# A change to a kernel

A Trainium2 kernel in Tile for eight cores. Each change is traced through the code before it is run; then its result is given, and at the end why.

## The reference

~~~python
import math
import jax, jax.numpy as jnp
from jax import lax
import numpy as np
D_MODEL = 1024
BATCH = 1
SEQ = 256
DEPTH = 1
POOL_WIDTH = D_MODEL // 2
POOL_WINDOWS = (2, 4, 8, 16)
N_POOL_GROUPS = 4
POOL_GROUP = POOL_WIDTH // N_POOL_GROUPS
HEAD_DIM = 64
N_Q_HEADS = (D_MODEL // 2) // HEAD_DIM
N_KV_HEADS = N_Q_HEADS // 4
Q_PER_KV = N_Q_HEADS // N_KV_HEADS
ATTN_WIDTH = N_Q_HEADS * HEAD_DIM
KV_WIDTH = N_KV_HEADS * HEAD_DIM
WINDOW = 128
BLOCK = 128
N_BUCKETS = 32
MAX_DISTANCE = 128
N_EXPERTS = 32
TOP_K = 4
D_FF = D_MODEL
SWIGLU_LIMIT = 7.0
SWIGLU_ALPHA = 1.702
RMS_EPS = 1e-5
IN_WIDTH = POOL_WIDTH + ATTN_WIDTH + 2 * KV_WIDTH + 2 * D_MODEL
SPLITS = (POOL_WIDTH,
          POOL_WIDTH + ATTN_WIDTH,
          POOL_WIDTH + ATTN_WIDTH + KV_WIDTH,
          POOL_WIDTH + ATTN_WIDTH + 2 * KV_WIDTH,
          POOL_WIDTH + ATTN_WIDTH + 2 * KV_WIDTH + D_MODEL)
kernel_name = "hybrid_pool_swa_sink_moe"
def rmsnorm(x, g):
    xf = x.astype(jnp.float32)
    y = xf * lax.rsqrt(jnp.mean(xf * xf, axis=-1, keepdims=True) + RMS_EPS)
    return (y * g.astype(jnp.float32)).astype(x.dtype)
def t5_bucket(dist):
    max_exact = N_BUCKETS // 2
    d = np.maximum(dist, 1).astype(np.float32)
    large = max_exact + (np.log(d / max_exact) / math.log(MAX_DISTANCE / max_exact)
                         * (N_BUCKETS - max_exact)).astype(np.int32)
    large = np.minimum(large, N_BUCKETS - 1)
    return np.where(dist < max_exact, dist, large).astype(np.int32)
def multiscale_pool(u, pool_w, pool_scale):
    B, S, _ = u.shape
    ug = u.reshape(B, S, N_POOL_GROUPS, POOL_GROUP).astype(jnp.float32)
    cs = jnp.cumsum(ug, axis=1)
    cs0 = jnp.pad(cs, ((0, 0), (1, 0), (0, 0), (0, 0)))
    pos = jnp.arange(1, S + 1, dtype=jnp.float32)
    means = []
    for g, w in enumerate(POOL_WINDOWS):
        lo = jnp.pad(cs0[:, :S + 1 - w, g], ((0, 0), (w - 1, 0), (0, 0)))
        cnt = jnp.minimum(pos, float(w))[None, :, None]
        means.append((cs[:, :, g] - lo) / cnt)
    z = (jnp.stack(means, axis=2) - ug).astype(u.dtype)
    z = jnp.einsum('bsgc,gcd->bsgd', z, pool_w)
    return z.reshape(B, S, POOL_WIDTH) * pool_scale
def sliding_window_attention(q, k, v, sinks, rel_bias):
    B, S, _ = q.shape
    nb = S // BLOCK
    qb = q.reshape(B, nb, BLOCK, N_KV_HEADS, Q_PER_KV, HEAD_DIM)
    k4 = k.reshape(B, S, N_KV_HEADS, HEAD_DIM)
    v4 = v.reshape(B, S, N_KV_HEADS, HEAD_DIM)
    pad = ((0, 0), (BLOCK, 0), (0, 0), (0, 0))
    kp, vp = jnp.pad(k4, pad), jnp.pad(v4, pad)
    blk = (B, nb, BLOCK, N_KV_HEADS, HEAD_DIM)
    kb = jnp.concatenate([kp[:, :S].reshape(blk), k4.reshape(blk)], axis=2)
    vb = jnp.concatenate([vp[:, :S].reshape(blk), v4.reshape(blk)], axis=2)
    qi = np.arange(BLOCK)[:, None]
    kj = np.arange(2 * BLOCK)[None, :]
    dist = BLOCK + qi - kj
    in_band = (dist >= 0) & (dist < WINDOW)
    bucket = t5_bucket(np.clip(dist, 0, None))
    bias = jnp.transpose(rel_bias[bucket].astype(jnp.float32), (2, 0, 1))
    bias = bias.reshape(N_KV_HEADS, Q_PER_KV, BLOCK, 2 * BLOCK)
    kpos = (np.arange(nb)[:, None, None] - 1) * BLOCK + kj[None]
    mask = in_band[None] & (kpos >= 0)
    scores = jnp.einsum('bnqhgd,bnkhd->bnhgqk', qb, kb,
                        preferred_element_type=jnp.float32) * (HEAD_DIM ** -0.5)
    scores = jnp.where(mask[None, :, None, None], scores + bias[None, None], -1e30)
    sink = jnp.broadcast_to(sinks.astype(jnp.float32).reshape(1, 1, N_KV_HEADS, Q_PER_KV, 1, 1),
                            scores.shape[:-1] + (1,))
    probs = jax.nn.softmax(jnp.concatenate([scores, sink], axis=-1), axis=-1)[..., :-1]
    out = jnp.einsum('bnhgqk,bnkhd->bnqhgd', probs.astype(v.dtype), vb)
    return out.reshape(B, S, ATTN_WIDTH)
def clamped_swiglu(hu):
    glu, lin = hu[..., ::2], hu[..., 1::2]
    glu = jnp.minimum(glu, SWIGLU_LIMIT)
    lin = jnp.clip(lin, -SWIGLU_LIMIT, SWIGLU_LIMIT)
    return glu * jax.nn.sigmoid(SWIGLU_ALPHA * glu) * (lin + 1.0)
def moe(h, w_router, b_router, w_up, b_up, w_down, b_down):
    B, S, D = h.shape
    t = h.reshape(-1, D)
    logits = (t @ w_router + b_router).astype(jnp.float32)
    top_vals, top_idx = lax.top_k(logits, TOP_K)
    top_w = jax.nn.softmax(top_vals, axis=-1)
    gates = jnp.einsum('tk,tke->te', top_w, jax.nn.one_hot(top_idx, N_EXPERTS, dtype=jnp.float32))
    out = jnp.zeros((t.shape[0], D), jnp.float32)
    for e in range(N_EXPERTS):
        act = clamped_swiglu(t @ w_up[e] + b_up[e])
        out = out + gates[:, e:e + 1] * (act @ w_down[e] + b_down[e]).astype(jnp.float32)
    return out.astype(h.dtype).reshape(B, S, D)
def setup_float32(seed: int = 0) -> dict:
    key = jax.random.key(0)
    ks = jax.random.split(key, 20)
    f32 = jnp.float32
    n = lambda k, shape, s: jax.random.normal(k, shape, f32) * s
    return {
        "x": n(ks[0], (BATCH, SEQ, D_MODEL), 1.0),
        "norm1_g": 1.0 + n(ks[1], (DEPTH, D_MODEL), 0.02),
        "w_in": n(ks[2], (DEPTH, D_MODEL, IN_WIDTH), D_MODEL ** -0.5),
        "pool_w": n(ks[3], (DEPTH, N_POOL_GROUPS, POOL_GROUP, POOL_GROUP), POOL_GROUP ** -0.5),
        "pool_scale": 1.0 + n(ks[4], (DEPTH, POOL_WIDTH), 0.02),
        "w_pool_proj": n(ks[5], (DEPTH, POOL_WIDTH, D_MODEL), POOL_WIDTH ** -0.5),
        "sinks": n(ks[6], (DEPTH, N_Q_HEADS), 1.0),
        "w_attn_proj": n(ks[7], (DEPTH, ATTN_WIDTH, D_MODEL), ATTN_WIDTH ** -0.5),
        "w_out": n(ks[8], (DEPTH, D_MODEL, D_MODEL), D_MODEL ** -0.5),
        "norm2_g": 1.0 + n(ks[9], (DEPTH, D_MODEL), 0.02),
        "w_router": n(ks[10], (DEPTH, D_MODEL, N_EXPERTS), D_MODEL ** -0.5),
        "b_router": n(ks[11], (DEPTH, N_EXPERTS), 0.01),
        "w_up": n(ks[12], (DEPTH, N_EXPERTS, D_MODEL, 2 * D_FF), D_MODEL ** -0.5),
        "b_up": n(ks[13], (DEPTH, N_EXPERTS, 2 * D_FF), 0.01),
        "w_down": n(ks[14], (DEPTH, N_EXPERTS, D_FF, D_MODEL), D_FF ** -0.5),
        "b_down": n(ks[15], (DEPTH, N_EXPERTS, D_MODEL), 0.01),
        "rel_bias": n(ks[16], (N_BUCKETS, N_Q_HEADS), 0.5),
        "final_g": 1.0 + n(ks[17], (D_MODEL,), 0.02),
    }
def reference_float32(x, norm1_g, w_in, pool_w, pool_scale, w_pool_proj, sinks, w_attn_proj, w_out,
              norm2_g, w_router, b_router, w_up, b_up, w_down, b_down, rel_bias, final_g):
    for l in range(DEPTH):
        h = rmsnorm(x, norm1_g[l])
        u, q, k, v, g_pool, g_attn = jnp.split(h @ w_in[l], SPLITS, axis=-1)
        y_pool = multiscale_pool(u, pool_w[l], pool_scale[l]) @ w_pool_proj[l]
        y_attn = sliding_window_attention(q, k, v, sinks[l], rel_bias) @ w_attn_proj[l]
        mixed = jax.nn.sigmoid(g_pool) * y_pool + jax.nn.sigmoid(g_attn) * y_attn
        x = x + mixed @ w_out[l]
        x = x + moe(rmsnorm(x, norm2_g[l]), w_router[l], b_router[l], w_up[l], b_up[l],
                    w_down[l], b_down[l])
    return rmsnorm(x, final_g)
_drawn_inputs = setup_float32
def setup_float32(seed=0):
    import zlib
    import numpy as np
    out = dict(_drawn_inputs(seed))
    spreads = {}
    factors = {'sinks': 2.829, 'b_up': 8.0, 'b_down': 8.0, 'final_g': 2.871}
    for name, (base, spread) in spreads.items():
        noise = np.random.default_rng([zlib.crc32(name.encode()), seed]).standard_normal(out[name].shape)
        drawn = base * np.exp(spread * noise) if base else spread * noise
        out[name] = __import__('jax').numpy.asarray(drawn.astype(out[name].dtype))
    for name, factor in factors.items():
        out[name] = (out[name] * factor).astype(out[name].dtype)
    return out
def setup_inputs():
    return {k: jnp.asarray(v).astype(jnp.bfloat16) for k, v in setup_float32(0).items()}
def reference(**inputs):
    out = reference_float32(**{k: v.astype(jnp.float32) for k, v in inputs.items()})
    return jax.tree.map(lambda v: v.astype(jnp.bfloat16), out)
~~~

## The kernel

This version passes the check below. Lines that stand in the diff are not repeated here, as marked.

~~~python
import math
import numpy as np
import ml_dtypes
from concourse import mybir, bass
G8 = [list(range(8))]
C = ("core_a", "core_b", "hbm")
AF = mybir.ActivationFunctionType
OP = mybir.AluOpType
BF = mybir.dt.bfloat16
F32 = mybir.dt.float32
AX = mybir.AxisListType
def input_shard_spec():
    return {
        "w_up": (None, C, None, None),
        "w_down": (None, C, None, None),
        "b_up": (None, C, None),
        "b_down": (None, C, None),
        "w_attn_proj": (None, None, C),
        "w_pool_proj": (None, None, C),
        "w_out": (None, C, None),
    }
def t5_bucket(dist):
    d = np.maximum(dist, 1).astype(np.float32)
    large = 16 + (np.log(d / 16) / math.log(128 / 16) * 16).astype(np.int32)
    large = np.minimum(large, 31)
    return np.where(dist < 16, dist, large).astype(np.int32)
def constants():
    onehot = np.zeros((33, 384), np.float32)
    for i in range(384):
        if 128 <= i <= 255:
            onehot[t5_bucket(np.array([255 - i]))[0], i] = 1.0
        else:
            onehot[32, i] = 1.0
    band = np.zeros((4, 256, 256), np.float32)
    for g, w in enumerate((2, 4, 8, 16)):
        for s in range(256):
            lo = max(0, s - w + 1)
# ... lines 38 to 50 stand in the diff
    sb = tc.alloc_tile_pool(name="sb", bufs=1)
    wpool = tc.alloc_tile_pool(name="wp", bufs=8)
    wk = tc.alloc_tile_pool(name="wk", bufs=2)
    ps = tc.alloc_tile_pool(name="ps", bufs=4, space=bass.MemoryType.PSUM)
    tags = ["bk", "acc"]
    def bank(shape, dt=F32):
# ... lines 57 to 76 stand in the diff
        t = st([128, 128], BF, name)
        nc.gpsimd.affine_select(t[:], ones[:], pattern, op, 0.0, base=base, channel_multiplier=mul)
        return t[:]
    mhalf = st([128, 1], F32, "mhalf")
    nc.gpsimd.memset(mhalf[:], -0.5)
# ... lines 82 to 89 stand in the diff
    nc.sync.dma_start(out=wA[:, :, 0:64], in_=wv[:, :, bass.ds(pid * 64 + 512, 64)])
    nc.sync.dma_start(out=wA[:, :, 64:128], in_=wv[:, :, bass.ds((pid // 4) * 64 + 1024, 64)])
    nc.sync.dma_start(out=wA[:, :, 128:192], in_=wv[:, :, bass.ds((pid // 4) * 64 + 1152, 64)])
    nc.sync.dma_start(out=wA[:, :, 192:256], in_=wv[:, :, bass.ds(pid * 64, 64)])
    rows = st([12, 128], BF, "rows")
    nc.scalar.dma_start(out=rows[0:8, :], in_=ins["norm1_g"][0].rearrange("(j p) -> j p", p=128))
    nc.scalar.dma_start(out=rows[8:12, :], in_=ins["pool_scale"][0].rearrange("(g d) -> g d", d=128))
# ... lines 97 to 103 stand in the diff
    wo = st([128, 1024], BF, "wo")
# ... lines 105 to 111 stand in the diff
    stream = []
    def piece(out_, in_):
        d = nc.sync.dma_start(out=out_, in_=in_)
        depth = 3 if len(stream) < 12 else 4
        if len(stream) >= depth:
            tc.add_manual_dep(d.ins, stream[-depth].ins.name, mybir.DependencyInfo(mybir.DependencyClass.Sync, mybir.DependencyReason.DATA), reason="throttle")
        stream.append(d)
# ... lines 119 to 125 stand in the diff
            nc.sync.dma_start(out=pw[:], in_=ins["pool_w"][0].rearrange("g (p k) d -> (g p) k d", k=4))
        if n == 4:
            nc.sync.dma_start(out=wpp[:], in_=ins["w_pool_proj"][0].rearrange("(g d) f -> d g f", d=128))
        if n == 5:
# ... lines 130 to 146 stand in the diff
                after(4 * h + k + 1)
            halves.append(t)
        wu.append(halves)
    def load_down(e):
        t = wpool.tile([128, 8, 1024], BF, name="w", tag="w")
        wdv = wd_d[e].rearrange("(j p) f -> p j f", p=128)
        for k in range(4):
            if e == 3 and k == 3:
                for q in range(2):
                    js = slice(4 * q, 4 * q + 4)
                    piece(t[:, js, 768:1024], wdv[:, js, 768:1024])
            elif e < 3:
                for q in range(2):
                    piece(t[:, 2 * k + q, :], wdv[:, 2 * k + q, :])
            else:
# ... lines 162 to 168 stand in the diff
    load_up(3)
# ... lines 170 to 176 stand in the diff
    iota1t = st([128, 2, 64], BF, "iota1")
    nc.gpsimd.iota(iota1t[:], [[0, 2], [1, 64]], base=1, channel_multiplier=0, allow_small_or_imprecise_dtypes=True)
    iota1 = iota1t[:].rearrange("p a b -> p (a b)")
    identf = st([128, 128], F32, "identf")
    nc.gpsimd.tensor_copy(identf[:], ident)
    quad = st([128, 4, 32], F32, "quad")
    nc.gpsimd.tensor_add(quad[:, 0, :], identf[:, 0:32], identf[:, 32:64])
    nc.gpsimd.tensor_add(quad[:, 1, :], identf[:, 64:96], identf[:, 96:128])
    nc.gpsimd.tensor_add(quad[:, 0, :], quad[:, 0, :], quad[:, 1, :])
    for c in range(1, 4):
        nc.gpsimd.tensor_copy(quad[:, c, :], quad[:, 0, :])
    sel = st([4, 4, 128], BF, "sel")
    nc.gpsimd.tensor_copy(sel[:], ident[0:4, 0:4].unsqueeze(2).to_broadcast([4, 4, 128]))
    sel2 = st([4, 4, 128], BF, "sel2")
# ... lines 191 to 206 stand in the diff
    ssq = st([128, 2], F32, "ssq")
    xn = st([128, 2, 1024], BF, "xn")
    rs1 = st([128, 2], F32, "rs1")
    hT = st([128, 8, 256], BF, "hT")
    cols = st([128, 12], BF, "cols")
    tp = bank([128, 12], BF)
    nc.tensor.transpose(tp[:], rows[:], ident[0:12, 0:12])
    nc.vector.tensor_copy(cols[:], tp[:])
    g1, psc = cols[:, 0:8], cols[:, 8:12]
    for b in range(2):
        nc.scalar.activation(xn[:, b, :], xs[:, b, :], AF.Square, accum_out=ssq[:, b : b + 1])
        nc.vector.tensor_scalar(rs1[:, b : b + 1], ssq[:, b : b + 1], 1.0 / 1024, 1e-5, OP.mult, OP.add)
        nc.gpsimd.tensor_tensor(rs1[:, b : b + 1], rs1[:, b : b + 1], mhalf[:], OP.pow)
        nc.vector.tensor_scalar(xn[:, b, :], xs[:, b, :], rs1[:, b : b + 1], None, OP.mult)
        tp = bank([128, 8, 128], BF)
        for j in range(8):
            nc.tensor.transpose(tp[:, j, :], xn[:, b, j * 128 : (j + 1) * 128], ident)
        nc.vector.tensor_tensor(hT[:, :, b * 128 : (b + 1) * 128], tp[:], g1.unsqueeze(2).to_broadcast([128, 8, 128]), OP.mult)
    qk = st([64, 2, 256], BF, "qk")
    qp = bank([64, 2, 256])
    for i in range(2):
        for j in range(8):
            nc.tensor.matmul(qp[:, i, :], wA[:, j, i * 64 : i * 64 + 64], hT[:, j, :], start=(j == 0), stop=(j == 7))
    nc.vector.tensor_scalar(qk[:, 0, :], qp[:, 0, :], 0.125, None, OP.mult)
    nc.scalar.copy(qk[:, 1, :], qp[:, 1, :])
    vu = st([128, 2, 128], BF, "vu")
    vp = bank([128, 2, 128])
    for b in range(2):
        for j in range(8):
# ... lines 236 to 242 stand in the diff
    nc.vector.tensor_reduce(nmx[:, 0:1], sp[:, 0:129], AX.X, OP.max, negate=True)
    nc.vector.tensor_reduce(nmx[:, 1:2], sp[:, 129:386], AX.X, OP.max, negate=True)
    pe = st([128, 386], BF, "pe")
    den = st([128, 2], F32, "den")
    nc.scalar.activation(pe[:, 0:129], sp[:, 0:129], AF.Exp, bias=nmx[:, 0:1], accum_out=den[:, 0:1])
    nc.scalar.activation(pe[:, 129:386], sp[:, 129:386], AF.Exp, bias=nmx[:, 1:2], accum_out=den[:, 1:2])
    rden = st([128, 2], F32, "rden")
    nc.vector.reciprocal(rden[:], den[:])
    pn = st([128, 3, 128], BF, "pn")
    nc.vector.tensor_scalar(pn[:, 0, :], pe[:, 0:128], rden[:, 0:1], None, OP.mult)
    nc.vector.tensor_scalar(pn[:, 1:3, :].rearrange("p a b -> p (a b)"), pe[:, 129:385], rden[:, 1:2], None, OP.mult)
    tp = bank([128, 3, 128], BF)
    for i in range(3):
        nc.tensor.transpose(tp[:, i, :], pn[:, i, :], ident)
# ... lines 257 to 264 stand in the diff
    azs = st([128, 256], BF, "azs")
    nc.vector.tensor_copy(azs[:], az[:])
    G1 = st([128, 8, 256], BF, "G1")
    def exchange(stream, dst, src, **kw):
        with tc.collective(replica_groups=G8, shared_outs=[dst], sems=1, stream=stream) as cc:
            (r,) = cc.sems
            inc = cc.remote_dma_broadcast_einops(dst, src, remote_sem=r, **kw)
            cc.wait_inc(r, inc, acquire=[dst])
    exchange("s0", G1[:], azs[:], repeat="R p f -> S p R f")
    th = st([128, 2, 256], F32, "th")
    gp = bank([128, 2, 256])
    for i in range(2):
        for j in range(8):
            nc.tensor.matmul(gp[:, i, :], wG[:, j, i * 128 : i * 128 + 128], hT[:, j, :], start=(j == 0), stop=(j == 7))
    nc.scalar.activation(th[:], gp[:], AF.Tanh, scale=0.5)
    tp = bank([128, 4, 128], BF)
    for k in range(4):
        nc.tensor.transpose(tp[:, k, :], pw[:, k, :], ident)
    pwT = st([128, 128, 4], BF, "pwT")
    for k in range(4):
        nc.vector.tensor_tensor(pwT[:, :, k].rearrange("d (g p) -> d g p", g=4), tp[:, k, :].rearrange("d (g p) -> d g p", g=4), psc.unsqueeze(2).to_broadcast([128, 4, 32]), OP.mult)
    M = st([128, 8, 128], BF, "M")
    for h in range(2):
        mp = bank([128, 4, 128])
        for k in range(4):
            c = 4 * h + k
            nc.tensor.matmul(mp[64:128, k, :], pwT[:, c * 16 : c * 16 + 16, :].rearrange("d p k -> d (p k)"), wpp[:, c // 2, :], start=True, stop=True)
        nc.scalar.copy(M[64:128, 4 * h : 4 * h + 4, :], mp[64:128])
    ya = bank([128, 256])
    yp = bank([128, 256])
    for c in range(8):
        nc.tensor.matmul(ya[:], wap[:, c, :], G1[0:64, c, :], start=(c == 0), stop=(c == 7))
        nc.tensor.matmul(yp[:], M[64:128, c, :], G1[64:128, c, :], start=(c == 0), stop=(c == 7))
    m1 = st([128, 256], F32, "m1")
    m2 = st([128, 256], F32, "m2")
    mx = st([128, 256], BF, "mx")
    nc.vector.scalar_tensor_tensor(m1[:], th[:, 0, :], 1.0, yp[:], OP.add, OP.mult)
# ... lines 302 to 309 stand in the diff
    bu = st([4, 2048], BF, "bu")
    bd = st([4, 1024], BF, "bd")
    nc.gpsimd.dma_start(out=bu[:], in_=ins["b_up"][0])
    nc.gpsimd.dma_start(out=bd[:], in_=ins["b_down"][0])
    wpart = st([128, 4, 2, 256], BF, "wpart")
    for a in range(2):
        for n in range(2):
            pb = bank([128, 512])
            nc.tensor.matmul(pb[:], mx[:, a * 128 : a * 128 + 128], wo[:, n * 512 : (n + 1) * 512], start=True, stop=True)
            if n == 0:
                nc.vector.tensor_scalar(wpart[:, 0:2, a, :], pb[:].rearrange("p (c f) -> p c f", c=2), 0.5, None, OP.mult)
            else:
                nc.scalar.mul(wpart[:, 2:4, a, :], pb[:].rearrange("p (c f) -> p c f", c=2), 0.5)
    RSP = "R (S q) c a f -> S (c a q) R f"
    def reduce_scatter(src, dst, extra, extra_ident):
        exchange("s1", dst[:], src[:], rearrange=RSP, sizes=dict(q=16))
        acc = bank([128, 256])
        nc.tensor.matmul(acc[:], extra_ident, extra, start=True, stop=False)
        for r in range(8):
            nc.tensor.matmul(acc[:], ident, dst[:, r, :], start=False, stop=(r == 7))
        return acc
    def norm_scale(acc, name):
        sq = st([128, 256], BF, name + "_sq")
        s = st([128, 1], F32, name + "_s")
        nc.scalar.activation(sq[:], acc, AF.Square, accum_out=s[:])
        tot = bank([128, 1])
        nc.tensor.matmul(tot[:], quad[:].rearrange("p c f -> p (c f)"), s[:], start=True, stop=True)
        r = st([128, 1], F32, name + "_r")
        nc.vector.tensor_scalar(r[:], tot[:], 1.0 / 1024, 1e-5, OP.mult, OP.add)
        nc.gpsimd.tensor_tensor(r[:], r[:], mhalf[:], OP.pow)
        return r
    R1 = st([128, 8, 256], BF, "R1")
    acc = reduce_scatter(wpart, R1, xo[:], ident)
    x2 = st([128, 256], F32, "x2")
    nc.vector.tensor_copy(x2[:], acc[:])
    r2 = norm_scale(acc[:], "n2")
    h2 = st([128, 256], F32, "h2")
    nc.vector.scalar_tensor_tensor(h2[:], x2[:], r2[:], gain2[:], OP.mult, OP.mult)
    h2b = st([128, 256], BF, "h2b")
    nc.vector.tensor_copy(h2b[:], h2[:])
    t2 = st([128, 4, 2, 256], BF, "t2")
    exchange("s2", t2[:], h2b[:], repeat="R (c a q) f -> S (R q) c a f", sizes=dict(a=2, c=4))
    wrf = st([128, 8, 32], F32, "wrf")
    nc.gpsimd.tensor_copy(wrf[:], wr[:])
    tpf = bank([128, 2, 128])
    for k in range(2):
        nc.tensor.transpose(tpf[:, k, :], h2[:, k * 128 : (k + 1) * 128], identf[:])
    h2T = st([128, 2, 128], F32, "h2T")
    nc.vector.tensor_copy(h2T[:], tpf[:])
    lp = bank([32, 32])
    for j in range(8):
        nc.tensor.matmul(lp[:], h2T[:, j % 2, (j // 2) * 32 : (j // 2) * 32 + 32], wrf[:, j, :], start=(j == 0), stop=(j == 7))
    lg = st([32, 32], F32, "lg")
    nc.vector.tensor_add(lg[:], lp[:], br[:])
    top = st([32, 8], F32, "top")
    nc.vector.max(top[:], lg[:])
    ntop = st([32, 1], F32, "ntop")
    nc.vector.tensor_scalar(ntop[:], top[:, 0:1], -1.0, None, OP.mult)
    ex = st([32, 32], F32, "ex")
    nc.scalar.activation(ex[:], lg[:], AF.Exp, bias=ntop[:])
    gs = st([32, 32], F32, "gs")
    gsum = st([32, 1], F32, "gsum")
    nc.vector.scalar_tensor_tensor(gs[:], lg[:], top[:, 3:4], ex[:], OP.is_ge, OP.mult, accum_out=gsum[:])
    grc = st([32, 1], F32, "grc")
    nc.vector.reciprocal(grc[:], gsum[:])
    gsb = st([32, 32], F32, "gsb")
    nc.vector.tensor_scalar(gsb[:], gs[:], grc[:], 0.5, OP.mult, OP.mult)
    gt = st([128, 2, 4], F32, "gt")
    exchange("s3", gt[:], gsb[:], rearrange="R (a q) (S e) -> S (R q) a e", sizes=dict(a=2, e=4))
    m = st([128, 2, 4], BF, "m")
    nc.vector.tensor_scalar(m[:], gt[:], 0.0, None, OP.is_gt)
    pp = bank([128, 2, 4])
    for a in range(2):
        nc.tensor.matmul(pp[:, a, :], (strict if a == 0 else incl), m[:, 0, :], start=True, stop=False)
        nc.tensor.matmul(pp[:, a, :], strict, m[:, 1, :], start=False, stop=True)
    pos = st([128, 2, 4], F32, "pos")
    nc.vector.scalar_tensor_tensor(pos[:], pp[:], 1.0, m[:], OP.add, OP.mult)
    cb = bank([1, 4])
    for a in range(2):
        nc.tensor.matmul(cb[:], ones[:, 0:1], m[:, a, :], start=(a == 0), stop=(a == 1))
    most = st([1, 1], mybir.dt.int32, "most")
    nc.vector.tensor_reduce(most[:], cb[:], AX.X, OP.max)
    P = st([128, 4, 2, 64], BF, "P")
    PG = st([128, 4, 2, 128], BF, "PG")
    S = st([128, 4, 2, 128], BF, "S")
    for e in range(4):
        for a in range(2):
            nc.vector.tensor_scalar(P[:, e, a, :], iota1[:, 0:64], pos[:, a, e : e + 1], None, OP.is_equal)
    for e in range(4):
# ... lines 399 to 405 stand in the diff
        gb = bank([128, 8, 64])
        for j in range(8):
            for a in range(2):
                nc.tensor.matmul(gb[:, j, :], t2[:, j // 2, a, j % 2 * 128 : j % 2 * 128 + 128], onehot[:, a, :], start=(a == 0), stop=(a == 1))
# ... lines 410 to 416 stand in the diff
        bks = [bank([128, 512]) for _ in range(2)]
        def mm(j, k):
            for h in range(2):
                cs = slice((2 * k + h) * 512, (2 * k + h + 1) * 512)
                o = bks[k][64 * h : 64 * h + 64, :]
                if j < 0:
                    nc.tensor.matmul(o, sel[:, e, 0:64], bu[:, cs], start=True, stop=False, skip_group_check=True)
                else:
                    nc.tensor.matmul(o, xg[:, j, :], w[j // 4][:, j % 4, cs], start=False, stop=(j == 7), skip_group_check=True)
        for j in range(-1, 8):
            if load and j in (0, 4):
                load(j)
            for k in range(2):
                mm(j, k)
        for k in range(2):
            b_ = bks[k]
            nc.vector.tensor_scalar(g[:, k, :], b_[:, 0::2], 7.0, None, OP.min)
            nc.scalar.activation(t[:, k, :], g[:, k, :], AF.Tanh, scale=0.851)
            nc.vector.tensor_scalar(l[:, k, :], b_[:, 1::2], 7.0, -7.0, OP.min, OP.max)
            nc.vector.scalar_tensor_tensor(l[:, k, :], l[:, k, :], 1.0, g[:, k, :], OP.add, OP.mult)
# ... lines 437 to 443 stand in the diff
                nc.tensor.transpose(tps[:, 2 * k + i, :], act[:, k, i * 128 : (i + 1) * 128], ident)
        nc.scalar.copy(actT[:].rearrange("p (k h i) s -> p k i h s", k=2, h=2), tps[:].rearrange("p (k i) (h s) -> p k i h s", k=2, h=2))
        return actT
    def down(e, act, w, dst, qs):
        b_ = bank([128, 4, 128])
        def mm(lhsT, r, **kw):
            for h in range(2):
                nc.tensor.matmul(b_[64 * h : 64 * h + 64, qs, :], lhsT, r.rearrange("p (q h i) -> p q h i", q=4, h=2)[:, qs, h, :], skip_group_check=True, **kw)
        mm(sel2[:, e, 0:64], bd[:, :], start=True, stop=False)
        for j in range(8):
            mm(act[:, j, :], w[:, j, :], start=False, stop=(j == 7))
# ... lines 455 to 462 stand in the diff
        for a in range(2):
            nc.tensor.transpose(tb[:, a, :], src[:, a, :], ident)
        nc.scalar.copy(dst, tb[:])
    acts = [up(0, gather(P[:, 0]), wu[0])]
    acts.append(up(1, gather(P[:, 1]), wu[1]))
    for e in range(4):
        spread(S[:, e], PG[:, e])
    down(0, flip(acts[0]), wd[0], Y[:, 0], ALL)
    scatter(S[:, 0], Y[:, 0], ALL, start=True)
    ow = wpool.tile([128, 4, 2048], BF, name="w", tag="w")
    owd = ow[:].rearrange("p a f -> p (a f)").rearrange("p (j f) -> p j f", j=8)
    count = nc.values_load(most[0:1, 0:1], min_val=0, max_val=256)
    with tc.If(count > 64, preferred_fallthrough_block=False):
        for e in range(4):
            pr = wk.tile([128, 2], F32, name="pr")
            nc.vector.tensor_copy(pr[:], pos[:, :, e])
            def reload(j):
                nc.gpsimd.dma_start(out=ow[:], in_=wu_d[e].rearrange("(j p) f -> p j f", p=128)[:, j : j + 4, :])
            with tc.For_i(0, 3):
                nc.vector.tensor_scalar(pr[:], pr[:], -64.0, None, OP.add)
                P2 = wk.tile([128, 2, 64], BF, name="P2")
                PG2 = wk.tile([128, 2, 128], BF, name="PG2")
                for a in range(2):
                    nc.vector.tensor_scalar(P2[:, a, :], iota1[:, 0:64], pr[:, a : a + 1], None, OP.is_equal)
                    nc.vector.tensor_scalar(PG2[:, a, :], iota1, pr[:, a : a + 1], gt[:, a, e : e + 1], OP.is_equal, OP.mult)
                S2 = wk.tile([128, 2, 128], BF, name="S2")
# ... lines 489 to 495 stand in the diff
        acts.append(up(e, gather(P[:, e]), wu[e]))
        if e == 2:
            down(1, flip(acts[1]), wd[1], Y[:, 1], ALL)
            scatter(S[:, 1], Y[:, 1], ALL)
    a2 = flip(acts[2])
    a3 = flip(acts[3])
    one = st([128, 1], F32, "one")
    nc.gpsimd.memset(one[:], 1.0)
    eps = st([128, 1], F32, "eps")
    nc.gpsimd.memset(eps[:], 1e-5)
# ... lines 506 to 551 stand in the diff
~~~

## The check

Each version is built for the chip and then run in the instruction-level simulator with its race detector on. The run must end, and the outputs must be finite and agree with the reference within bounds. A version can fail by a data race, a semaphore race, a deadlock, NaN or inf, wrong values, a read of memory that it has not written, or a refusal by the build. The simulator fills memory that was never written with NaN and refuses most reads of bytes that still belong to an earlier tile. Tile gives a tile its slot at its first write; tiles of one tag take their slots in the order in which the code first writes them, while other ready work may be reordered; a deadlock over slots is found when the kernel is built.

## Change 1, to the kernel above

~~~diff
--- before.py
+++ after.py
@@ -38,13 +38,14 @@
             band[g, lo : s + 1, s] = 1.0 / min(s + 1, w)
             band[g, s, s] -= 1.0
     b = ml_dtypes.bfloat16
+    band = np.concatenate([band[:, 0:128, 0:144], band[:, 128:256, 128:256]], 2)
     return onehot.astype(b), band.astype(b)
 def kernel(tc, ins, outs):
     nc = tc.nc
     onehot_np, band_np = constants()
     c_onehot = nc.inline_tensor(onehot_np, name="c_onehot")
     c_band = nc.inline_tensor(band_np, name="c_band")
-    skew = nc.dram_tensor("skew_rows", [128, 384], BF)
+    skew = nc.dram_tensor("skew_row", [1, 384], BF)
     x = ins["x"][0]
     w_in = ins["w_in"][0]
     out = outs[0][0]
@@ -57,20 +58,22 @@
         t = tags[0]
         tags.append(tags.pop(0))
         return ps.tile(shape, dt, name="bk", tag=t)
-    share = {"xs": "b0", "part0": "b0", "wpart": "b0", "xn": "b1", "R1": "b1", "full": "b1", "hT": "b7", "bu": "b7", "wap": "b8", "bd": "b8", "G1": "b2", "R20": "b2", "fin": "b2", "wA": "b4", "Y": "b4", "wG": "b5", "t2": "b5", "th": "b6", "S": "b6", "wo": "b9", "R21": "b9", "part1": "b10", "M": "b10", "m1": "c1", "m2": "c2", "qk": "c3", "h2": "c3", "pwT": "c4", "P": "c4", "pw": "c5", "h2T": "c5", "wpp": "c6", "wrf": "c6", "vrow": "c7", "pn": "c7", "pT": "c8", "oh": "c8", "gt_": "c9", "PG": "c9"}
+    share = {"xs": "b0", "part0": "b0", "wpart": "b0", "xn": "b1", "R1": "b1", "full0": "b1", "hT": "b7", "bu": "b7", "wap": "b8", "bd": "b8", "G1": "b2", "R20": "b2", "wA": "b4", "Y": "b4", "wG": "b5", "t2": "b5", "fin": "b5", "th": "b6", "S": "b6", "wo": "b9", "R21": "b9", "part1": "b10", "M": "b10", "m1": "c1", "m2": "c2", "qk": "c3", "h2": "c3", "pwT": "c4", "P": "c4", "pw": "c5", "h2T": "c5", "wpp": "c6", "wrf": "c6", "BB": "c7", "PG": "c9", "gain2": "c11", "full1": "c1", "full2": "c2", "part2": "c3", "R22": "c8", "oh": "c8"}
     def st(shape, dt, name):
         return sb.tile(shape, dt, name=name, tag=share.get(name, name))
     pid = nc.sync.partition_id()
     warm = st([128, 1], F32, "warm")
     nc.gpsimd.memset(warm[:], 0.0)
     nc.scalar.activation(warm[:], warm[:], AF.Exp)
+    SEG = [(0, 0, 128), (512, 2, 64), (768, 3, 64)]
     xs = st([128, 2, 1024], BF, "xs")
     for b in range(2):
         nc.sync.dma_start(out=xs[:, b, :], in_=x[b * 128 : (b + 1) * 128, :])
     wu_d = ins["w_up"][0]
     wd_d = ins["w_down"][0]
     first = wpool.tile([128, 4, 2048], BF, name="w", tag="w")
-    nc.sync.dma_start(out=first[:, 0, 0:1024], in_=wu_d[0][0:128, 0:1024])
+    for q in range(2):
+        nc.sync.dma_start(out=first[:, 0, q * 1024 : q * 1024 + 1024], in_=wu_d[0][0:128, q * 1024 : q * 1024 + 1024])
     ones = st([128, 128], BF, "ones")
     nc.gpsimd.memset(ones[:], 1.0)
     def mask(name, pattern, op, base, mul):
@@ -82,8 +85,9 @@
     ident = mask("ident", [[-1, 128]], OP.is_equal, 0, 1)
     oh = st([33, 384], BF, "oh")
     nc.scalar.dma_start(out=oh[:], in_=c_onehot[:, :])
-    rb = st([32, 1], BF, "rb")
-    nc.sync.dma_start(out=rb[:], in_=ins["rel_bias"][:, bass.ds(pid, 1)])
+    rbw = st([33, 1], BF, "rbw")
+    nc.gpsimd.memset(rbw[32:33, :], -1e30)
+    nc.sync.dma_start(out=rbw[0:32, :], in_=ins["rel_bias"][:, bass.ds(pid, 1)])
     wA = st([128, 8, 256], BF, "wA")
     wG = st([128, 8, 256], BF, "wG")
     wv = w_in.rearrange("(j p) f -> p j f", p=128)
@@ -97,7 +101,7 @@
     BB = st([128, 386], BF, "BB")
     sk1 = st([128, 1], BF, "sk1")
     nc.sync.dma_start(out=sk1[:], in_=ins["sinks"][0, bass.ds(pid, 1)].partition_broadcast(128))
-    band = st([128, 2, 256], BF, "band")
+    band = st([128, 272], BF, "band")
     pw = st([128, 4, 128], BF, "pw")
     wpp = st([128, 4, 128], BF, "wpp")
     wap = st([64, 8, 128], BF, "wap")
@@ -105,7 +109,7 @@
     xo = st([128, 256], BF, "xo")
     xo_view = x.rearrange("(a s q) f -> s a q f", a=2, s=8)
     grow = st([4, 256], BF, "grow")
-    frow = st([4, 2, 128], BF, "frow")
+    frow = st([4, 256], BF, "frow")
     wr = st([128, 8, 32], BF, "wr")
     br = st([32, 32], BF, "br")
     wu, wd = [], []
@@ -119,7 +123,7 @@
     def extra(n):
         if n == 1:
             nc.sync.dma_start(out=wG[:, :, 0:128], in_=wv[:, :, bass.ds(pid * 128 + 1280, 128)])
-            nc.sync.dma_start(out=band[:], in_=c_band[bass.ds(pid // 2, 1)].rearrange("o (b p) s -> p (o b) s", p=128))
+            nc.sync.dma_start(out=band[:], in_=c_band[bass.ds(pid // 2, 1)].rearrange("o p s -> p (o s)"))
         if n == 2:
             nc.sync.dma_start(out=wG[:, :, 128:256], in_=wv[:, :, bass.ds(pid * 128 + 2304, 128)])
         if n == 3:
@@ -130,17 +134,17 @@
             nc.sync.dma_start(out=wap[:], in_=ins["w_attn_proj"][0].rearrange("(c r) f -> r c f", r=64))
         if n == 6:
             nc.sync.dma_start(out=wo[:], in_=ins["w_out"][0])
-            for c in range(4):
-                nc.sync.dma_start(out=xo[c * 32 : c * 32 + 32, :], in_=xo_view[bass.ds(pid, 1), :, :, c * 256 : c * 256 + 256].rearrange("s a q f -> (s a) q f"))
-        if n == 7:
             nc.sync.dma_start(out=wr[:], in_=ins["w_router"][0].rearrange("(j p) e -> p j e", p=128))
+        if 7 <= n < 11:
+            c = n - 7
+            nc.sync.dma_start(out=xo[c * 32 : c * 32 + 32, :], in_=xo_view[bass.ds(pid, 1), :, :, c * 256 : c * 256 + 256].rearrange("s a q f -> (s a) q f"))
     def load_up(e, after=lambda n: None):
         halves = []
         for h in range(2):
             t = first if e == 0 and h == 0 else wpool.tile([128, 4, 2048], BF, name="w", tag="w")
             for k in range(4):
                 for q in range(2):
-                    if e == 0 and h == 0 and k == 0 and q == 0:
+                    if e == 0 and h == 0 and k == 0:
                         continue
                     qs = slice(q * 1024, (q + 1) * 1024)
                     piece(t[:, k, qs], wu_d[e].rearrange("(j p) f -> p j f", p=128)[:, 4 * h + k, qs])
@@ -162,7 +166,7 @@
                 piece(t[:, :, k * 256 : (k + 1) * 256], wdv[:, :, k * 256 : (k + 1) * 256])
         wd.append(t)
     load_up(0, extra)
-    load_up(1)
+    load_up(1, lambda n: extra(n + 8))
     load_down(0)
     load_up(2)
     load_down(1)
@@ -170,7 +174,8 @@
     load_down(2)
     load_down(3)
     nc.gpsimd.dma_start(out=grow[:], in_=ins["norm2_g"][0].rearrange("(c f) -> c f", c=4))
-    nc.gpsimd.dma_start(out=frow[:], in_=ins["final_g"].rearrange("(h c f) -> c h f", h=2, c=4))
+    for lo, c0, f in SEG:
+        nc.gpsimd.dma_start(out=frow[:, lo // 4 : lo // 4 + f], in_=ins["final_g"][c0 * 256 : c0 * 256 + 4 * f].rearrange("(c f) -> c f", c=4))
     nc.gpsimd.dma_start(out=br[:], in_=ins["b_router"][0].partition_broadcast(32))
     strict = mask("strict", [[1, 128]], OP.is_gt, 0, -1)
     incl = mask("incl", [[1, 128]], OP.is_ge, 0, -1)
@@ -191,16 +196,14 @@
     nc.gpsimd.tensor_scalar(sel2[:], sel[:], 2.0, None, OP.mult)
     blk = st([4, 4, 32], BF, "blk")
     nc.gpsimd.tensor_copy(blk[:], sel[:, :, 0:32])
-    rbw = st([33, 128], BF, "rbw")
-    nc.gpsimd.memset(rbw[32:33, :], -1e30)
-    nc.vector.tensor_copy(rbw[0:32, :], rb[:].to_broadcast([32, 128]))
-    bp = bank([128, 384])
+    flipm = mask("flipm", [[1, 128]], OP.is_equal, -127, 1)
+    bp = bank([1, 384])
     nc.tensor.matmul(bp[:], rbw[:], oh[:], start=True, stop=True)
-    vrow = st([128, 384], BF, "vrow")
+    vrow = st([1, 384], BF, "vrow")
     nc.vector.tensor_copy(vrow[:], bp[:])
     nc.scalar.dma_start(out=skew[:, :], in_=vrow[:])
-    sk = skew[:, :].flatten()[127 : 127 + 128 * 383].rearrange("(p w) -> p w", w=383)
-    nc.scalar.dma_start(out=BB[:, 129:385], in_=sk[:, 0:256])
+    sk = skew[0, :]
+    nc.scalar.dma_start(out=BB[:, 129:385], in_=bass.AP(sk.tensor, sk.offset, [[1, 128], [1, 256]]))
     nc.gpsimd.tensor_copy(BB[:, 128:129], sk1[:])
     nc.gpsimd.tensor_copy(BB[:, 385:386], sk1[:])
     nc.gpsimd.tensor_copy(BB[:, 0:128], BB[:, 257:385])
@@ -236,7 +239,7 @@
             nc.tensor.matmul(vp[:, b, :], hT[:, j, b * 128 : (b + 1) * 128], wA[:, j, 128:256], start=(j == 0), stop=(j == 7))
     nc.scalar.copy(vu[:], vp[:])
     sp = bank([128, 386])
-    nc.tensor.matmul(sp[:], ident, BB[:], start=True, stop=False, skip_group_check=True)
+    nc.tensor.matmul(sp[:], flipm, BB[:], start=True, stop=False, skip_group_check=True)
     nc.tensor.matmul(sp[:, 0:128], qk[:, 0, 0:128], qk[:, 1, 0:128], start=False, stop=True, skip_group_check=True)
     nc.tensor.matmul(sp[:, 129:385], qk[:, 0, 128:256], qk[:, 1, :], start=False, stop=True, skip_group_check=True)
     nmx = st([128, 2], F32, "nmx")
@@ -257,8 +260,9 @@
     pT = st([128, 3, 128], BF, "pT")
     nc.vector.tensor_copy(pT[:], tp[:])
     az = bank([128, 256])
-    for b in range(2):
-        nc.tensor.matmul(az[64:128, :], vu[:, b, 64:128], band[:, b, :], start=(b == 0), stop=(b == 1), skip_group_check=True)
+    nc.tensor.matmul(az[64:128, 0:128], vu[:, 0, 64:128], band[:, 0:128], start=True, stop=True, skip_group_check=True)
+    nc.tensor.matmul(az[64:128, 128:256], vu[:, 1, 64:128], band[:, 144:272], start=True, stop=False, skip_group_check=True)
+    nc.tensor.matmul(az[64:128, 128:144], vu[:, 0, 64:128], band[:, 128:144], start=False, stop=True, skip_group_check=True)
     nc.tensor.matmul(az[0:64, 0:128], vu[:, 0, 0:64], pT[:, 0, :], start=True, stop=True, skip_group_check=True)
     nc.tensor.matmul(az[0:64, 128:256], vu[:, 0, 0:64], pT[:, 1, :], start=True, stop=False, skip_group_check=True)
     nc.tensor.matmul(az[0:64, 128:256], vu[:, 1, 0:64], pT[:, 2, :], start=False, stop=True, skip_group_check=True)
@@ -302,8 +306,8 @@
     nc.vector.scalar_tensor_tensor(m2[:], th[:, 1, :], 1.0, ya[:], OP.add, OP.mult)
     nc.vector.tensor_add(mx[:], m1[:], m2[:])
     gain2 = st([128, 256], F32, "gain2")
-    gainf = st([128, 2, 128], F32, "gainf")
-    for dst, row in ((gain2[:], grow[:]), (gainf[:].rearrange("p h f -> p (h f)"), frow[:].rearrange("c h f -> c (h f)"))):
+    gainf = st([128, 256], F32, "gainf")
+    for dst, row in ((gain2[:], grow[:]), (gainf[:], frow[:])):
         gb_ = bank([128, 256])
         nc.tensor.matmul(gb_[:], blk[:].rearrange("p a b -> p (a b)"), row, start=True, stop=True)
         nc.scalar.copy(dst, gb_[:])
@@ -399,7 +403,7 @@
         for a in range(2):
             nc.vector.tensor_scalar(PG[:, e, a, :], iota1, pos[:, a, e : e + 1], gt[:, a, e : e + 1], OP.is_equal, OP.mult)
     tags[:] = ["bk"]
-    acc4 = [[ps.tile([128, 4, 128], F32, name="acc", tag="acc") for _ in range(2)] for _ in range(2)]
+    acc4 = [[ps.tile([128, 2, 2, 128], F32, name="acc", tag="acc") for _ in range(2)] for _ in range(2)]
     ALL = slice(0, 4)
     def gather(onehot):
         xg = wk.tile([128, 8, 64], BF, name="xg")
@@ -410,7 +414,7 @@
         nc.scalar.copy(xg[:], gb[:])
         return xg
     def up(e, xg, w, tag="act", load=None):
-        act = wk.tile([128, 2, 256], BF, name="act", tag=tag)
+        act = wk.tile([128, 2, 256], BF, name="act", tag=tag, bufs=1 if load else 2)
         g = wk.tile([128, 2, 256], BF, name="g")
         t = wk.tile([128, 2, 256], BF, name="t")
         l = wk.tile([128, 2, 256], BF, name="l")
@@ -437,7 +441,7 @@
             nc.vector.scalar_tensor_tensor(act[:, k, :], t[:, k, :], 1.0, l[:, k, :], OP.add, OP.mult)
         return act
     def flip(act, tag="actT"):
-        actT = wk.tile([128, 8, 64], BF, name="actT", tag=tag)
+        actT = wk.tile([128, 8, 64], BF, name="actT", tag=tag, bufs=2 if tag == "actT" else 1)
         tps = bank([128, 4, 128], BF)
         for k in range(2):
             for i in range(2):
@@ -455,8 +459,11 @@
         nc.scalar.copy(dst[:, qs, :], b_[:, qs, :])
     def scatter(s_, y, qs, start=False):
         for a in range(2):
-            for h in range(2):
-                nc.tensor.matmul(acc4[a][h][:, qs, :], s_[64 * h : 64 * h + 64, a, :], y[64 * h : 64 * h + 64, qs, :], start=start, stop=True, skip_group_check=True)
+            for qp in range(2):
+                lo, hi = max(qs.start, 2 * qp), min(qs.stop, 2 * qp + 2)
+                if lo < hi:
+                    for h in range(2):
+                        nc.tensor.matmul(acc4[h][qp][:, a, lo - 2 * qp : hi - 2 * qp, :], s_[64 * h : 64 * h + 64, a, :], y[64 * h : 64 * h + 64, lo:hi, :], start=start, stop=True, skip_group_check=True)
     Y = st([128, 4, 4, 128], BF, "Y")
     def spread(dst, src):
         tb = bank([128, 2, 128], BF)
@@ -489,7 +496,7 @@
                 spread(S2[:], PG2)
                 a_ = flip(up(e, gather(P2), [ow, ow], "act2", reload), "actT2")
                 nc.gpsimd.dma_start(out=owd, in_=wd_d[e].rearrange("(j p) f -> p j f", p=128))
-                Y2 = wk.tile([128, 4, 128], BF, name="Y2")
+                Y2 = wk.tile([128, 4, 128], BF, name="Y2", bufs=1)
                 down(e, a_, owd, Y2, ALL)
                 scatter(S2, Y2, ALL)
     for e in (2, 3):
@@ -506,46 +513,71 @@
     nc.scalar.activation(warm[:], a3[:, 0, 0:1], AF.Sqrt, scale=0.0, bias=one[:])
     down(2, a2, wd[2], Y[:, 2], ALL)
     scatter(S[:, 2], Y[:, 2], ALL)
-    parts = [st([128, 4, 2, 128], BF, "part%d" % hf) for hf in range(2)]
-    R2 = [st([128, 8, 128], BF, "R2%d" % hf) for hf in range(2)]
-    rows_ = [st([128, 130], mybir.dt.int16, "rows%d" % hf) for hf in range(2)]
-    full = st([128, 2, 4, 2, 130], mybir.dt.int16, "full")
+    F = [f for _, _, f in SEG]
+    parts = [st([128, 4, 2, f], BF, "part%d" % i) for i, f in enumerate(F)]
+    R2 = [st([128, 8, f], BF, "R2%d" % i) for i, f in enumerate(F)]
+    mine = [st([128, f + 2], mybir.dt.int16, "mine%d" % i) for i, f in enumerate(F)]
+    full = [st([128, 4 + (i == 2), 2, f + 2], mybir.dt.int16, "full%d" % i) for i, f in enumerate(F)]
     sq = st([128, 128], BF, "sq")
-    def collect(hf):
-        exchange("s4" if hf == 0 else "s6", R2[hf][:], parts[hf][:], rearrange=RSP, sizes=dict(q=16))
-        b_ = bank([128, 128])
+    def collect(i):
+        lo, c0, f = SEG[i]
+        exchange("r%d" % i, R2[i][:], parts[i][:], rearrange=RSP, sizes=dict(q=16))
+        b_ = bank([128, f])
         for c in range(4):
-            cc_ = slice((2 * hf + c // 2) * 32, (2 * hf + c // 2) * 32 + 32)
-            nc.tensor.matmul(b_[c * 32 : c * 32 + 32, :], identf[cc_, cc_], x2[cc_, c % 2 * 128 : c % 2 * 128 + 128], start=True, stop=False, skip_group_check=True, tile_position=(cc_.start, c * 32))
+            cb_ = c0 + c * f // 256
+            rows_ = slice(cb_ * 32, cb_ * 32 + 32)
+            nc.tensor.matmul(b_[c * 32 : c * 32 + 32, :], identf[rows_, rows_], x2[rows_, c * f % 256 : c * f % 256 + f], start=True, stop=False, skip_group_check=True, tile_position=(rows_.start, c * 32))
         for r in range(8):
-            nc.tensor.matmul(b_[:], ident, R2[hf][:, r, :], start=False, stop=(r == 7), skip_group_check=True)
-        nc.scalar.activation(sq[:], b_[:], AF.Square, accum_out=rows_[hf][:, 128:130].bitcast(F32))
-        nc.vector.tensor_mul(rows_[hf][:, 0:128].bitcast(BF), b_[:], gainf[:, hf, :])
-        exchange("s5" if hf == 0 else "s7", full[:, hf], rows_[hf][:], repeat="R (c a q) f -> S (R q) c a f", sizes=dict(a=2, c=4))
+            nc.tensor.matmul(b_[:], ident, R2[i][:, r, :], start=False, stop=(r == 7), skip_group_check=True)
+        nc.scalar.activation(sq[:, 0:f], b_[:], AF.Square, accum_out=mine[i][:, f : f + 2].bitcast(F32))
+        nc.vector.tensor_mul(mine[i][:, 0:f].bitcast(BF), b_[:], gainf[:, lo // 4 : lo // 4 + f])
+        exchange("g%d" % i, full[i][:, 0:4], mine[i][:], repeat="R (c a q) f -> S (R q) c a f", sizes=dict(a=2, c=4))
+    def squares(i):
+        return full[i][:, :, :, F[i] : F[i] + 2].bitcast(F32).rearrange("p c a o -> p a (c o)")
     for q in range(4):
         down(3, a3, wd[3], Y[:, 3], slice(q, q + 1))
         scatter(S[:, 3], Y[:, 3], slice(q, q + 1))
-        for a in range(2):
-            for h in range(2):
-                (nc.scalar.copy if h else nc.vector.tensor_copy)(parts[q // 2][:, q % 2 * 2 + h, a, :], acc4[a][h][:, q, :])
-        if q % 2 == 1:
-            collect(q // 2)
-    ssum = st([128, 2], F32, "ssum")
+        for h in range(2):
+            src = acc4[h][q // 2][:, :, q % 2, :]
+            if q < 2:
+                dst = parts[0][:, 2 * q + h, :, :]
+            else:
+                dst = parts[q - 1][:, 2 * h : 2 * h + 2, :, :].rearrange("p c a f -> p a c f")
+                src = src.rearrange("p a (c f) -> p a c f", c=2)
+            (nc.scalar.copy if h else nc.vector.tensor_copy)(dst, src)
+        if q > 0:
+            collect(q - 1)
+    ssum = st([128, 2, 2], F32, "ssum")
     rf = st([128, 2], F32, "rf")
-    nc.vector.tensor_reduce(ssum[:], full[:, :, :, :, 128:130].bitcast(F32).rearrange("p h c a o -> p a h (c o)"), AX.XY, OP.add)
-    nc.scalar.activation(rf[:], ssum[:], AF.Sqrt, scale=1.0 / 1024, bias=eps[:])
+    for i in range(2):
+        nc.vector.tensor_reduce(ssum[:, i, :], squares(i), AX.X, OP.add)
+    nc.vector.tensor_add(full[2][:, 4, :, 64:66].bitcast(F32).rearrange("p a o -> p (a o)"), ssum[:, 0, :], ssum[:, 1, :])
+    nc.vector.tensor_reduce(ssum[:, 0, :], squares(2), AX.X, OP.add)
+    nc.scalar.activation(rf[:], ssum[:, 0, :], AF.Sqrt, scale=1.0 / 1024, bias=eps[:])
     nc.vector.reciprocal(rf[:], rf[:])
     fin = st([128, 2, 1024], BF, "fin")
     ov = out.rearrange("(a p) d -> p a d", a=2)
+    def finish(a, i, cl, eng):
+        lo, _, f = SEG[i]
+        src = full[i][:, cl, a, 0:f].bitcast(BF)
+        dst = fin[:, a, lo + cl.start * f : lo + cl.stop * f].rearrange("p (c f) -> p c f", f=f)
+        if eng == "act":
+            nc.scalar.mul(dst, src, rf[:, a : a + 1])
+        else:
+            nc.vector.tensor_scalar(dst, src, rf[:, a : a + 1], None, OP.mult)
+    def store(a, lo, hi):
+        nc.sync.dma_start(out=ov[:, a, lo:hi], in_=fin[:, a, lo:hi])
+    half = [slice(0, 2), slice(2, 4)]
     for a in range(2):
-        for hf in range(2):
-            cs = slice(hf * 512, hf * 512 + 512)
-            src = full[:, hf, :, a, 0:128].bitcast(BF)
-            dst = fin[:, a, cs].rearrange("p (c f) -> p c f", c=4)
-            if (a, hf) == (1, 1):
-                nc.scalar.mul(dst, src, rf[:, a : a + 1])
-            else:
-                nc.vector.tensor_scalar(dst, src, rf[:, a : a + 1], None, OP.mult)
-            nc.sync.dma_start(out=ov[:, a, cs], in_=fin[:, a, cs])
+        if a == 0:
+            for k in range(2):
+                finish(a, 0, half[k], "dve")
+                store(a, 256 * k, 256 * k + 256)
+        else:
+            finish(a, 0, ALL, "dve")
+            store(a, 0, 512)
+        finish(a, 1, ALL, "act" if a == 0 else "dve")
+        finish(a, 2, ALL, "act" if a == 1 else "dve")
+        store(a, 512, 1024)
     for p_ in (ps, wk, wpool, sb):
         p_.release()
~~~

### Trace

1. Hunks in order.
- `band` is repacked to (4, 128, 272), and `skew` becomes one row.
- `share` is rewritten: `full0` in b1, `fin` in b5, `full1`/`full2`/`part2`/`R22` in c1/c2/c3/c8. `vrow`, `pn` and `pT` leave sharing.
- `SEG` is new, and the first weight block loads in two DMAs.
- `rbw` is [33, 1] and is loaded directly. `frow` is flat.
- The `xo` loads move to n = 7..10, reached partly through `load_up(1, ...)`.
- `flipm` is added, and `BB` is read by an overlapping access pattern.
- The `az` band matmuls are split in three.
- `gainf` is flat.
- `acc4` tiles become [128, 2, 2, 128], indexed `[h][qp]`, and `scatter` follows.
- `act`, `actT` and `Y2` get explicit `bufs`.
- The tail runs in three segments, with streams r0..r2 and g0..g2.

2. Bias path. Formerly row p, column w read flat index 127 + 383p + w of rows of 384, which is element 127 - p + w. Now `[[1, 128], [1, 256]]` gives BB[p, w] = skew[p + w]. `flipm` is one where -127 + k + m = 0, so sp row m takes BB row 127 - m, element 127 - m + w. The same value arrives. The sink columns are equal on all partitions, so the flip leaves them alone, and `BB[:, 0:128]` copies flipped columns consistently. `rbw[32:33]` has its memset and rows 0:32 their DMA before the matmul. M = 1 gives `bp` [1, 384] in 1536 bytes of one bank.

3. Band. The widest window is 16, so source row 127 reaches output column 142 at most, and columns 0:144 of the upper block hold everything. Columns 144:272 hold the lower diagonal block. The `az` order on partitions 64:128 is: columns 0:128 started and finished; columns 128:256 started; then 128:144 added with `start=False`. The second start clears the bits of 0:128, but nothing accumulates there later, so the finished data stays. The addition meets bits set by the matmul just before it. That sum is right.

4. Loads. `after(4 * h + k + 1)` gives n = 1..8 for expert 0 and, through `n + 8`, 9..16 for expert 1. `xo` quarters c = 0, 1 come at n = 7, 8 and c = 2, 3 at n = 9, 10. All four exist before `reduce_scatter` reads `xo`. The skipped k = 0 pieces of `first` are both issued at the top. `wr` moves to n = 6 and is still written.

5. Tags. Could a shared slot be claimed before its former owner is done, or in a circle? `m1` and `m2` end at `mx`, `h2` at the router transposes, `oh` at `bp`, `t2` at the last gather. `full1`, `full2`, `part2`, `R22` and `fin` are first written later than those in code order, and no former owner needs them. No circle is visible in the printed lines.

6. Scatter, first call: `scatter(S[:, 0], Y[:, 0], ALL, start=True)`. A tile [128, 2, 2, 128] in fp32 is 2048 bytes per partition, one whole bank. The axis after the partitions is now a, the token half.
- a = 0, qp = 0: lo, hi = 0, 2; the matmul into `acc4[h][0][:, 0, 0:2, :]` writes columns 0..255 of the bank with `start=True`.
- a = 0, qp = 1: the same on `acc4[h][1]`.
- a = 1, qp = 0: `acc4[h][0][:, 1, 0:2, :]` writes columns 256..511 of the same bank, again with `start=True`.

What does the second start do to the first half? The Trainium skill's PSUM page says a first-flag matmul clears the written bits over the whole 2 KiB bank on every quadrant it writes, leaving the data. M = 128, so all four quadrants are covered. After the call, columns 0..255 hold expert 0's data with clear bits, and columns 256..511 have set bits.

7. Second call for the same banks. If the count exceeds 64, the overflow block's `scatter(S2, Y2, ALL)` comes between; otherwise the next is `scatter(S[:, 1], Y[:, 1], ALL)`. Either has `start=False`. For a = 0 the target is columns 0..255 with clear bits, so the matmul overwrites instead of adding, then sets the bits. For a = 1 the bits are set, so it adds. Thus the first expert's result on tokens 0..127 is lost in all four accumulators, on every core.

Did the former layout have this? `acc4[a][h][:, qs, :]` with ALL was one matmul covering a whole bank, so each bank saw a single start. The change introduces the second. `skip_group_check=True` means the group check is not asked, and the skill's page says such a loss raises no error.

8. Can anything restore the lost sum? Matmuls on TensorE complete in program order, and the tail only copies `acc4` out. Experts 2 and 3 add to expert 1 alone. The loss stands.

9. Tail layout. `down` maps column q·256 + h·128 + i to `Y[64h.., q, i]`. For q < 2, `parts[0][:, 2 * q + h]` is chunk 2q + h of 128 columns. For q = 2, c = 2h + i // 64 in `parts[1]`; q = 3 fills `parts[2]`. `collect(0)`, `collect(1)` and `collect(2)` follow at q = 1, 2, 3, each after its part is complete.

10. Residual in `collect`. For i = 0, cb_ = 0, 0, 1, 1 with columns 0, 128, 0, 128; for i = 1, cb_ = 2 with 0, 64, 128, 192; for i = 2, cb_ = 3. These match `x2`. The four starts lie in four different quadrants, so none clears another's bits, and the eight additions land on set bits.

11. Norm. `full[2]` has five slots. Slots 0..3 arrive through g2, and slot 4's two fp32 words are written by `tensor_add` before `squares(2)` reads all five. Byte offsets are multiples of four (row 132, field at 128). `frow` and `gainf` offsets 0, 128 and 192 agree with `lo // 4`. `finish` and `store` cover columns 0..1023 for both halves. Whether ten stream names fit any limit is not shown, and the Trainium skill does not say.

12. Weighing. The bias, band, tags and tail hold together. The certain fault is in `scatter`: two starts in one bank, with accumulation going on into the first half. The output stays finite, since expert 1's data is a valid number. Tokens 0..127 lack one of four local experts on each of eight cores, a quarter of the experts, and with four experts chosen per token that is far beyond rounding. No race or unwritten read is expected to precede it. The forecast is a completed run with wrong values in the first half of the tokens.

Verdict before the run: it gives wrong values (chance of passing: 6 in 100).

### Result

The version gave wrong values.

~~~text
AssertionError: relative error 1.520225e-01 > 2e-2
assert 0.15202246383667312 < 0.02
~~~

## Trying a fix

Steps 6 and 7 found it: the a = 1 start clears the bits of columns 0..255, so the next scatter overwrites expert 0's sum for tokens 0..127. That gives the relative error 0.152 against 2e-2. A repair must start each bank once, at a = 0, keeping the layout.

~~~diff
--- before.py
+++ after.py
@@ -464,5 +464,5 @@
                 if lo < hi:
                     for h in range(2):
-                        nc.tensor.matmul(acc4[h][qp][:, a, lo - 2 * qp : hi - 2 * qp, :], s_[64 * h : 64 * h + 64, a, :], y[64 * h : 64 * h + 64, lo:hi, :], start=start, stop=True, skip_group_check=True)
+                        nc.tensor.matmul(acc4[h][qp][:, a, lo - 2 * qp : hi - 2 * qp, :], s_[64 * h : 64 * h + 64, a, :], y[64 * h : 64 * h + 64, lo:hi, :], start=(start and a == 0), stop=True, skip_group_check=True)
     Y = st([128, 4, 4, 128], BF, "Y")
     def spread(dst, src):
~~~

For each accumulator the a = 0 matmul clears the whole bank and sets columns 0..255. The a = 1 matmul then finds clear bits in columns 256..511 and overwrites them, so both halves start fresh and all later calls add. The risk is the order of the two matmuls within a bank, which rests on code order in TensorE's queue, and a smaller value error hidden behind this one. The tail traced clean, so a pass is likely. Chance of passing: 93 in 100.

The patched version passed the check.

The pass confirms that the second start was the only fault the check met; the patched version was not run on a chip. The patch cures the loss: all four accumulators keep expert 0's data, and the patch gives up no part of the change. "must start each bank once" is too strong: by the Trainium skill's PSUM page, a zero memset with no start on any matmul also serves on trn2.

## Why change 1 failed

The case turns on the zero region of the Trainium skill's PSUM page: a first-flag matmul clears written bits over the whole 2 KiB bank on the quadrants it writes, not over its own columns. Formerly `acc4[a][h][:, qs, :]` with `ALL` filled a bank in one matmul, so each bank saw a single start. By the same page a chip loses the sum too, without an error (not run).

The trace in hindsight. Steps 6 and 7 decided it, and they hold: two starts in one 2048-byte bank, then an overwrite at the next scatter. Step 5 left a doubt over the tags ("No circle is visible in the printed lines"), and step 11 left the stream names open. The patched version differs from the failing one only in the start flag, so it keeps the tags, streams, bias and tail, and its pass settles those doubts for the check. The trace named no second fault, and the run showed none.

To carry over. When a PSUM accumulator is re-laid so that several matmuls fill one bank, count the starts per bank and quadrant: only the first matmul there may carry the flag if any column written earlier is still to be accumulated onto.
